# A change to a kernel

A Trainium2 kernel in raw Bass. Each change is traced through the code before it is run; then its result is given, and at the end why.

## The inputs

From the reference program:

~~~python
D_MODEL = 1024
BATCH = 1
SEQ = 1024
DEPTH = 1
DEC_BATCH = 1
DEC_SEQ = 1024
PAST_LEN = 128
MIX_WIDTH = D_MODEL
ATTN_WIDTH = MIX_WIDTH // 2
POOL_WIDTH = MIX_WIDTH - ATTN_WIDTH
HEAD_DIM = 64
N_HEADS = ATTN_WIDTH // HEAD_DIM
N_KV_HEADS = 2
GQA_GROUP = N_HEADS // N_KV_HEADS
KV_WIDTH = N_KV_HEADS * HEAD_DIM
ROT_PAIRS = HEAD_DIM // 4
ROPE_THETA = 10000.0
GRID_W = 64
Q_BLOCK = 128
POOL_WINDOWS = (2, 4, 8, 16)
N_POOL_GROUPS = len(POOL_WINDOWS)
POOL_GROUP_W = POOL_WIDTH // N_POOL_GROUPS
IN_WIDTH = ATTN_WIDTH + 2 * KV_WIDTH + POOL_WIDTH
N_EXPERTS = 16
CAPACITY_FACTOR = 2
D_FF = 2048
LN_EPS = 1e-5
RMS_EPS = 1e-6
ALPHA = (2.0 * DEPTH) ** 0.25
BETA = (8.0 * DEPTH) ** -0.25
kernel_name = "hybrid_attn_pool_ec_moe_encoder"
_drawn_inputs = setup_inputs
def setup_inputs(seed: int = 0) -> dict:
    key = jax.random.key(seed)
    ks = jax.random.split(key, 20)
    f32 = jnp.float32
    nrm = lambda k, shape, s: jax.random.normal(k, shape, f32) * s
    return {
        "x_prompt": jax.random.normal(ks[0], (BATCH, SEQ, D_MODEL), f32),
        "x_sample": jax.random.normal(ks[1], (DEC_BATCH, DEC_SEQ, D_MODEL), f32),
        "ln_in_g": 1.0 + nrm(ks[2], (D_MODEL,), 0.02),
        "ln_in_b": nrm(ks[3], (D_MODEL,), 0.02),
        "w_in": nrm(ks[4], (DEPTH, D_MODEL, IN_WIDTH), D_MODEL ** -0.5),
        "q_norm_g": 1.0 + nrm(ks[5], (DEPTH, HEAD_DIM), 0.02),
        "k_norm_g": 1.0 + nrm(ks[6], (DEPTH, HEAD_DIM), 0.02),
        "w_pool": nrm(ks[7], (DEPTH, N_POOL_GROUPS, POOL_GROUP_W, POOL_GROUP_W), POOL_GROUP_W ** -0.5),
        "pool_scale": 1.0 + nrm(ks[8], (DEPTH, POOL_WIDTH), 0.02),
        "w_out": nrm(ks[9], (DEPTH, MIX_WIDTH, D_MODEL), BETA * MIX_WIDTH ** -0.5),
        "ln1_g": 1.0 + nrm(ks[10], (DEPTH, D_MODEL), 0.02),
        "ln1_b": nrm(ks[11], (DEPTH, D_MODEL), 0.02),
        "w_router": nrm(ks[12], (DEPTH, D_MODEL, N_EXPERTS), D_MODEL ** -0.5),
        "w_gate": nrm(ks[13], (DEPTH, N_EXPERTS, D_MODEL, D_FF), D_MODEL ** -0.5),
        "w_up": nrm(ks[14], (DEPTH, N_EXPERTS, D_MODEL, D_FF), D_MODEL ** -0.5),
        "w_down": nrm(ks[15], (DEPTH, N_EXPERTS, D_FF, D_MODEL), BETA * D_FF ** -0.5),
        "ln2_g": 1.0 + nrm(ks[16], (DEPTH, D_MODEL), 0.02),
        "ln2_b": nrm(ks[17], (DEPTH, D_MODEL), 0.02),
    }
def setup_inputs(seed=0):
    import zlib
    import numpy as np
    out = dict(_drawn_inputs(seed))
    spreads = {}
    factors = {'ln_in_b': 2.867,
     'q_norm_g': 8.0,
     'k_norm_g': 8.0,
     'pool_scale': 7.677,
     'ln1_g': 2.688,
     'ln1_b': 2.755,
     'ln2_g': 2.855,
     'ln2_b': 2.874}
    for name, (base, spread) in spreads.items():
        noise = np.random.default_rng([zlib.crc32(name.encode()), seed]).standard_normal(out[name].shape)
        drawn = base * np.exp(spread * noise) if base else spread * noise
        out[name] = __import__('jax').numpy.asarray(drawn.astype(out[name].dtype))
    for name, factor in factors.items():
        out[name] = (out[name] * factor).astype(out[name].dtype)
    return out
~~~

## The kernel

This version passes the check below. Parts that the changes do not touch are left out, as marked.

~~~python
import numpy as np
from contextlib import ExitStack
import concourse.bass as bass
from concourse import mybir
def encoder_layer(nc, x, ln_in_g, ln_in_b, w_in, qk_gain, w_pool, pool_scale, w_out, ln1_g, ln1_b, w_router,
                  w_gate, w_up, w_down, ln2_g, ln2_b, rope_cos, rope_sin, pool_edge, eye, flip, out):
    f32, f32r, u32 = mybir.dt.float32, mybir.dt.float32r, mybir.dt.uint32
    ALU, ACT, AX = mybir.AluOpType, mybir.ActivationFunctionType, mybir.AxisListType
    P = 128
    TOK, D = x.shape
    GROUPS = 2
    SEQ = TOK // GROUPS
    KD = D // P
    HD = 64
    HEADS, KVH = 8, 2
# ... lines 16 to 18 left out
    WINDOWS = (2, 4, 8, 16)
    PAD = max(WINDOWS) // 2
    NW = len(WINDOWS)
    E, _, F = w_gate.shape
    KF = F // P
    CAP = 2 * SEQ // E
    LN_EPS, RMS_EPS, ALPHA = 1e-5, 1e-6, 2.0 ** 0.25
    TILES = TOK // P
    GT = SEQ // P
    def dram(name, shape, dt=f32):
        return nc.dram_tensor(name, shape, dt, kind="Internal").ap()
    xln_d = dram("xln_d", (TOK, D))
# ... lines 31 to 34 left out
    ut_d = dram("ut_d", (NW, P, TOK))
    h_d = dram("h_d", (TOK, D))
    acc_d = dram("acc_d", (TOK, D))
    ctx = ExitStack()
    with ctx:
        def sem(name):
            return ctx.enter_context(nc.semaphore(name))
        def alloc(stack):
            return lambda name, shape, dt=f32: stack.enter_context(nc.sbuf_tensor(name, shape, dt))
        def palloc(stack):
            return lambda name, shape, dt=f32: stack.enter_context(nc.psum_tensor(name, shape, dt))
# ... lines 46 to 54 left out
        gain_b = sb("gain_b", [P, 2, D])
# ... lines 56 to 63 left out
        W_RING = 3
        early = sb("early", [P, max(GT * (QC + 2 * HD), W_RING * D)])
# ... lines 66 to 68 left out
        wo_raw = early[:, 0:W_RING * D].rearrange("p (k c) -> p k c", c=D)
# ... lines 70 to 80 left out
        xin = sb("xin", [P, 2, D])
# ... lines 82 to 89 left out
        xln = sb("xln", [P, 2, D])
        qkv = sb("qkv", [P, 2, KVH, KVC])
        ust = sb("ust", [P, 2, NW, 2 * P])
# ... lines 93 to 101 left out
        SLOTS = KVH * GROUPS
        QH = HEADS // KVH
        PAIR_H = QH // 2
        mix_at = sb("mix_at", [P, KVH, PAIR_H, TOK])
        mix_pl = sb("mix_pl", [P, NW, TOK])
        sB = ExitStack()
        sb, pb = alloc(sB), palloc(sB)
        QB = 2 * P
        NQB = QH * SEQ // QB
        kd_h = sb("kd_h", [P, GT, P], f32r)
        kd_l = sb("kd_l", [P, GT, P], f32r)
        kt_h = sb("kt_h", [P, 2 * SEQ], f32r)
        kt_l = sb("kt_l", [P, 2 * SEQ], f32r)
        v_hl = sb("v_hl", [P, GT, P], f32r)
        q_hl = sb("q_hl", [P, 2, GT, P], f32r)
        qt_hl = sb("qt_hl", [P, 2, SEQ], f32r)
        prob = sb("prob", [P, 2, SEQ])
        pt_h = sb("pt_h", [P, 2, GT, QB], f32r)
# ... lines 120 to 126 left out
        upad = sb("upad", [P, SEQ + 2 * PAD])
        win_a = sb("win_a", [P, SEQ + 2 * PAD])
        win_b = sb("win_b", [P, SEQ + 2 * PAD])
        edge_t = sb("edge_t", [P, NW, 2, PAD])
        wp_sb = sb("wp_sb", [P, NW, P])
        psc = sb("psc", [P, NW])
        ps_s = [pb(f"ps_s{i}", [P, SEQ]) for i in range(2)]
# ... lines 134 to 136 left out
        sB.close()
        sc = ExitStack()
        sb, pb = alloc(sc), palloc(sc)
        KM = w_out.shape[0] // P
        wo_h = sb("wo_h", [P, KM, D], f32r)
        wo_l = sb("wo_l", [P, KM, D], f32r)
        wr_sb = sb("wr_sb", [P, KD, E])
        mx_h = sb("mx_h", [P, 2, KM, P], f32r)
        mx_l = sb("mx_l", [P, 2, KM, P], f32r)
        res = sb("res", [P, 2, D])
        hid = sb("hid", [P, 2, D])
        acc = sb("acc", [P, 2, D])
        ht = sb("ht", [P, KD, P])
        ps_o = [pb(f"ps_o{i}", [P, D]) for i in range(2)]
        ps_ht = pb("ps_ht", [P, KD, P])
        ps_l = pb("ps_l", [P, 512])
# ... lines 153 to 159 stand in the diff
        r_ready, c_var, c_sd, h_ready = sem("r_ready"), sem("c_var"), sem("c_sd"), sem("h_ready")
        h_st = [sem(f"h_st{i}") for i in range(2)]
        acc_st = [sem(f"acc_st{i}") for i in range(2)]
        acc_ready, ht_done, ht_ready, l_done, l_ready = (sem("acc_ready"), sem("ht_done"), sem("ht_ready"),
                                                         sem("l_done"), sem("l_ready"))
        se = ExitStack()
        sb, pb = alloc(se), palloc(se)
        RING = 4
        CHUNK = KD * 2 * P
        w_raw = sb("w_raw", [P, RING, CHUNK])
        w_h = sb("w_h", [P, RING, CHUNK], f32r)
        w_l = sb("w_l", [P, RING, CHUNK], f32r)
        C2 = GROUPS * CAP
        hh = sb("hh", [P, KF, C2], f32r)
        hl = sb("hl", [P, KF, C2], f32r)
        x_h = sb("x_h", [P, KD, C2], f32r)
        x_l = sb("x_l", [P, KD, C2], f32r)
        xg = sb("xg", [P, GROUPS, D])
        ysb = sb("ysb", [P, GROUPS, D])
# ... lines 179 to 183 left out
        ln_more = sb("ln_more", [P, LN_SLOTS - GROUPS - W_RING, D])
        ln_slot = ([xg[:, k, :] for k in range(GROUPS)] + [early[:, k * D:(k + 1) * D] for k in range(W_RING)]
                   + [ln_more[:, k, :] for k in range(LN_SLOTS - GROUPS - W_RING)])
# ... lines 187 to 192 left out
        HALF = SEQ // 2
        GOFF = E
# ... lines 195 to 212 left out
        ps_y = [pb(f"ps_y{i}", [P, D]) for i in range(GROUPS)]
# ... lines 214 to 242 left out
        LN_TURNS = ((0, 1, 2), (3, 4, 5), (6, 7))
        def x_bank(n, start):
            if not start:
                return ps_x[:, :, :]
            return ps_y[n // 2][:, (n % 2) * 512:(n % 2 + 1) * 512].rearrange("p (k t) -> p k t", t=P)
        def used(e, c):
            if c < NUP:
                return gu_done, GU * e + 3 * (c // 2) + (3 if c % 2 else 1)
            return dn_done, (KF // 2) * e + (c - NUP) + 1
        def landed(e, c):
            return W_ROUND * e + 16 * (2 * (c // RING) + 2 if c < NUP else 2 * (NUP // RING) + (c - NUP) // RING + 1)
        stage_over = sem("stage_over")
        ident_ready = sem("ident_ready")
        b_const, q_in, k_in, v_in = sem("b_const"), sem("q_in"), sem("k_in"), sem("v_in")
        k_hi, k_split, v_hi, v_split = sem("k_hi"), sem("k_split"), sem("v_hi"), sem("v_split")
        q_split = sem("q_split")
        s_done, max_ready, exp_ready, t_done = sem("s_done"), sem("max_ready"), sem("exp_ready"), sem("t_done")
# ... lines 260 to 266 stand in the diff
        NSTEP = QH * GT
        k_turn_at = {6: (0, 0), 8: (0, 1), 22: (1, 0), 24: (1, 1)}
        q_turn_at = {3: 0, 5: 1}
        def before_step(t, last):
            found = []
            if t in k_turn_at and not last:
                found.append(("K", *k_turn_at[t]))
            if t < NSTEP and t % GT in q_turn_at and not (last and t // GT + 1 == QH):
                found.append(("Q", (t // GT + 1) % QH, q_turn_at[t % GT]))
            return found
        def after_step(t, start):
            pv = t // 2 - 1 if t % 2 == 0 else None
            add = (t - 3) // 2 if t % 2 == 1 else None
            back = (t - 4) // 2 if t % 2 == 0 else None
            if back is not None and (back // (NQB // QH)) % 2 == 0:
                back = None
            return tuple(None if b is not None and (b < 0 and start or b >= NQB) else b for b in (pv, add, back))
        def turns_of(last):
            found = []
            for t in range(NSTEP + (3 if last else 0)):
# ... lines 287 to 319 left out
        def _(sp):
# ... lines 321 to 340 left out
            def load_k(s, first):
                rows = bass.ds(at(sp, s * SEQ), SEQ)
# ... lines 343 to 345 left out
            def load_v(s, first):
                rows = bass.ds(at(sp, s * SEQ), SEQ)
# ... lines 348 to 350 left out
            def load_q(s, first):
                rows = bass.ds(at(sp, s * SEQ), SEQ)
# ... lines 353 to 386 left out
                sp.wait_ge(xln_st[tt], 16 * PAIRS)
                sp.wait_ge(q_st[tt], 16 * PAIRS)
                sp.wait_ge(k_st[tt], 16 * PAIRS)
                sp.wait_ge(v_st[tt], 16 * PAIRS)
                sp.wait_ge(u_st[tt], 8 * PAIRS)
            for dst, src in ((ident2[0:HD, :], eye[0:HD, 0:HD]), (ident2[HD:P, :], eye[0:HD, 0:HD]),
                             (edge_t[:, :, :, :], pool_edge.rearrange("p (w s n) -> p w s n", w=NW, s=2)),
                             (wp_sb[:, :, :], w_pool.rearrange("w c d -> c w d")),
                             (psc[:, :], pool_scale)):
                sp.dma_start(dst, src).then_inc(b_const, 16)
            def stage_b(s, first, last_s):
                if not last_s:
                    load_k(s + 1, False)
                    load_v(s + 1, False)
                    load_q(s + 1, False)
            steps(sp, SLOTS, stage_b)
            sp.wait_ge(k_split, 2 * SLOTS)
# ... lines 404 to 412 stand in the diff
            stage_end(sp, 2)
            for k in range(2):
                sp.dma_start(res[:, k, :], xln_d[k * P:(k + 1) * P, :]).then_inc(res_in[k], 16)
            def stage_c(b, first, last_b):
                rows = [bass.ds(at(sp, (2 * b + k) * P), P) for k in range(2 if last_b else 4)]
                for sl in range(2):
                    i = 2 * b + sl
                    if not last_b:
                        sp.wait_ge(r_ready, 2 * i + 2)
                        sp.dma_start(res[:, sl, :], xln_d[rows[2 + sl], :]).then_inc(res_in[sl], 16)
                    sp.wait_ge(h_ready, i + 1)
                    sp.dma_start(h_d[rows[sl], :], hid[:, sl, :]).then_inc(h_st[sl], 16)
                    sp.wait_ge(acc_ready, i + 1)
                    sp.dma_start(acc_d[rows[sl], :], acc[:, sl, :]).then_inc(acc_st[sl], 16)
            steps(sp, TILES // 2, stage_c)
            for sl in range(2):
# ... lines 429 to 450 left out
            def stage_e(e, first, last_e):
                ex = bass.ds(e, 1)
                for c in range(NCHUNK):
                    if not (first and c < RING):
                        sp.wait_ge(w_lo, NCHUNK * e + c - RING + 1)
                    if c < NUP:
                        j, kh = divmod(c, 2)
# ... lines 458 to 467 left out
                    if last_e:
                        for move, i in LN_MOVES.get(c, ()):
# ... lines 470 to 476 left out
        def _(pe):
# ... lines 478 to 545 left out
            def scores(s, t, kt_at, early, q_number):
                h = t // GT
                keys = [bass.ds(at(pe, kt_at + c * 512), 512) for c in range(SEQ // 512)]
                if t % GT == 0:
                    pe.wait_ge(m_free, q_number + 1)
                if not early:
                    pe.wait_ge(exp_ready, NSTEP * s + t - 1)
                q = qt_hl[:, h % 2, (t % GT) * P:(t % GT + 1) * P]
                for c in range(SEQ // 512):
                    cols = slice(c * 512, (c + 1) * 512)
                    nc.tensor.matmul(ps_s[t % 2][:, cols], q, kt_h[:, keys[c]], start=True, stop=False)
                    last = nc.tensor.matmul(ps_s[t % 2][:, cols], q, kt_l[:, keys[c]], start=False, stop=True)
                last.then_inc(s_done, 1)
            for lo in range(2):
# ... lines 560 to 563 left out
                for c in range(GT):
                    last = nc.tensor.transpose(ps_s[lo][:, c * P:(c + 1) * P].bitcast(f32r), (kd_h, kd_l)[lo][:, c, :],
# ... lines 566 to 572 left out
            pe.wait_ge(b_const, 80)
            def stage_b(s, first, last_s):
                here = at(pe, (s % 2) * SEQ)
                there = at(pe, ((s + 1) % 2) * SEQ)
                def m_turn(what):
                    pe.wait_ge(m_free, turn_no(s, last_s, what))
                def transposes(t):
                    pe.wait_ge(exp_ready, NSTEP * s + t + 1)
                    for r in range(2):
                        if not (first and t == 0):
                            pe.wait_ge(pt_lo, 2 * (NSTEP * s + t) + r - 1)
# ... lines 584 to 587 left out
                def values(b):
                    pe.wait_ge(pt_lo, 2 * (NSTEP * s + 2 * b + 2))
                    if b == 0:
                        pe.wait_ge(v_split, s + 1)
                    if not (first and b == 0):
                        pe.wait_ge(o_ready, NQB * s + b)
# ... lines 594 to 597 left out
                    last.then_inc(pv_done, 1)
                def add_halves(b):
                    pe.wait_ge(o_ready, NQB * s + b + 1)
# ... lines 601 to 611 left out
                for t in range(NSTEP + (3 if last_s else 0)):
                    if t < NSTEP:
                        if t + 2 < NSTEP:
                            scores(s, t + 2, here, False, q_turn(s, first, last_s, (t + 2) // GT))
                        elif not last_s:
                            scores(s + 1, t + 2 - NSTEP, there, False, q_turn(s + 1, False, None, 0))
                        for what in before_step(t, last_s):
                            ahead = what[0] == "K" or what[1] == 0
                            through_m(turn_no(s, last_s, what), what, s + 1 if ahead else s)
                        transposes(t)
                    pv, add, bk = after_step(t, first)
                    if pv is not None:
                        values(pv)
                    if add is not None:
                        add_halves(add)
                    if bk is not None:
                        back(bk)
            steps(pe, SLOTS, stage_b)
            for n in range(GROUPS * NW):
# ... lines 631 to 637 stand in the diff
                last.then_inc(pm_done, 1)
            stage_end(pe, 2)
            def out_proj(i, sl, c, start, first_tile):
                if c == 0:
                    pe.wait_ge(mx_lo, i + 1)
                if not start:
                    pe.wait_ge(r_ready, 2 * i - 3 + c)
                for k in range(KM):
                    if first_tile and c == 0:
                        pe.wait_ge(wo_lo, k + 1)
                    cols = slice(c * 512, (c + 1) * 512)
                    for n, (a, w) in enumerate(((mx_h, wo_h), (mx_h, wo_l), (mx_l, wo_h))):
                        last = nc.tensor.matmul(ps_o[sl][:, cols], a[:, sl, k, :], w[:, k, cols],
                                                start=k == 0 and n == 0, stop=k == KM - 1 and n == 2)
                last.then_inc(o_done, 1)
            def h_transposes(i, sl, start):
                pe.wait_ge(h_ready, i + 1)
# ... lines 655 to 700 left out
            def x_round(e, n, start):
                g, r = divmod(n, KD // 4)
# ... lines 703 to 743 left out
            def stage_e(e, first, last_e):
# ... lines 745 to 750 left out
                for m in range(KF // 2):
# ... lines 752 to 757 left out
                    for kk, g in (((0, 0), (1, 0), (0, 1), (1, 1)) if own else ((0, 0), (0, 1), (1, 0), (1, 1))):
                        k = 2 * m + kk
                        tok = slice(g * CAP, (g + 1) * CAP)
                        for q, (a, w) in enumerate(((hh, w_h), (hh, w_l), (hl, w_h))):
                            for c2 in range(D // 512):
                                last = nc.tensor.matmul(
                                    ps_y[g][:, c2 * 512:(c2 + 1) * 512], a[:, k, tok],
                                    w[:, c % RING, kk * D + c2 * 512:kk * D + (c2 + 1) * 512],
# ... lines 766 to 776 left out
        def _(act):
# ... lines 778 to 782 left out
            def xt_hi_copy(j, hf, free):
                for tt in range(2):
# ... lines 785 to 787 left out
                    nc.scalar.activation(xt_h[:, hf, :, tt * P:(tt + 1) * P], ps_xt[tt][:, :, :], ACT.Copy).then_inc(xt_hi, 1)
            def squares(j, tt, start):
# ... lines 790 to 798 left out
                nc.scalar.activation(qkv[:, tt, :, KVC - HD:KVC],
                                     ps_kv[:, KVW:2 * KVW].rearrange("p (v c) -> p v c", c=HD), ACT.Copy).then_inc(v_ready, 1)
                act.wait_ge(ss_ready, i + 1)
                nc.scalar.activation(rn[:, tt, 0:HEADS + KVH], ss[:, tt, 0:HEADS + KVH], ACT.Sqrt,
                                     bias=eps[:, 1:2], scale=1.0 / HD).then_inc(rms_sd, 1)
            def u_copy(j, hf, cp, free, b):
# ... lines 805 to 807 left out
                nc.scalar.activation(ust[:, hf, 2 * cp:2 * cp + 2, :], ps_u[cp][:, :, :], ACT.Copy).then_inc(u_ready, 1)
# ... lines 809 to 824 left out
            def win_hi_copy(k):
                act.wait_ge(win_in[k % RAW], 16 * (k // RAW + 1))
                nc.scalar.activation(win_h[:, k, :], win_raw[k % RAW], ACT.Copy).then_inc(win_hi, 1)
# ... lines 828 to 834 left out
            nc.scalar.activation(ident_r[:, :], ident[:, :], ACT.Copy).then_inc(ident_ready, 1)
            steps(act, PAIRS // 2, stage_a)
            stage_end(act, 1)
            def k_hi_copy():
                act.wait_ge(k_in, 16)
                for d in range(2):
                    last = nc.scalar.activation(kd_h[:, :, d * HD:(d + 1) * HD], k_raw[:, :, :], ACT.Copy)
                last.then_inc(k_hi, 1)
            def v_hi_copy(s, first):
                act.wait_ge(v_in, 16 * s + 16)
                if not first:
                    act.wait_ge(pv_done, NQB * s)
                nc.scalar.activation(v_hl[:, :, 0:HD], v_raw[:, :, :], ACT.Copy).then_inc(v_hi, 1)
            def from_m(number, what, kt_at):
                act.wait_ge(m_full, number + 1)
                src = ps_m[:, :, :].rearrange("p c t -> p (c t)")
                if what[0] == "K":
                    _, lo, r = what
                    nc.scalar.activation((kt_h, kt_l)[lo][:, bass.ds(kt_at + r * 512, 512)], src, ACT.Copy).then_inc(m_free, 1)
                else:
                    _, h, r = what
                    last = nc.scalar.activation(qt_hl[:, h % 2, r * 512:(r + 1) * 512], src, ACT.Copy, scale=HD ** -0.5)
                    last.then_inc(m_free, 1)
            def exp(s, t, early):
                act.wait_ge(max_ready, NSTEP * s + t + 1)
                if not early:
                    act.wait_ge(t_done, 2 * (NSTEP * s + t - 1))
# ... lines 862 to 867 stand in the diff
                nc.scalar.activation((kt_h, kt_l)[lo][:, 0:SEQ], ps_s[lo][:, :], ACT.Copy).then_inc(kt_free, 1)
            for n, what in enumerate(first_turns):
                from_m(n, what, 0)
            v_hi_copy(0, True)
            exp(0, 0, True)
            exp(0, 1, True)
            def stage_b(s, first, last_s):
                def hi(t):
                    b = t // 2
                    for r in range(2):
                        act.wait_ge(t_done, 2 * (NSTEP * s + t) + r + 1)
                        if t % 2 == 0 and r == 0 and not (first and b < 2):
                            act.wait_ge(pv_done, NQB * s + b - 1)
                        nc.scalar.activation(pt_h[:, b % 2, 4 * r:4 * r + 4, (t % 2) * P:(t % 2 + 1) * P],
                                             ps_t[r][:, :, :], ACT.Copy).then_inc(pt_hi, 1)
                there = at(act, ((s + 1) % 2) * SEQ)
                col = at(act, s * SEQ + (s // 2) * (2 * SEQ))
                col_before = 0 if first else at(act, s * SEQ - SEQ + ((s - 1) // 2) * (2 * SEQ))
                mix = mix_at.rearrange("p v j t -> p (v j t)")
                for t in range(NSTEP + (3 if last_s else 0)):
                    if t < NSTEP:
                        for what in before_step(t, last_s):
                            from_m(turn_no(s, last_s, what), what, there)
                        hi(t)
                        if t + 2 < NSTEP:
                            exp(s, t + 2, False)
# ... lines 894 to 899 stand in the diff
                        if pv == -1:
                            v_hi_copy(s, False)
                    if bk is not None:
                        act.wait_ge(m_full, turn_no(s, last_s, ("back", bk)) + 1)
                        pair, qb = divmod(bk % NQB, GT)
                        off = pair * TOK + (qb % (GT // 2)) * QB
                        nc.scalar.activation(mix[:, bass.ds((col if bk >= 0 else col_before) + off, QB)],
                                             ps_m[:, 0:2, :].rearrange("p c t -> p (c t)"), ACT.Copy).then_inc(m_free, 1)
            steps(act, SLOTS, stage_b)
            def mix_hi(i, sl, start):
                if not start:
                    act.wait_ge(o_done, 2 * i - 2)
# ... lines 912 to 932 stand in the diff
                nc.scalar.activation(logits[:, bass.ds(i, 1), :], ps_l[:, 0:E].unsqueeze(1), ACT.Copy).then_inc(l_ready, 1)
            def ht_copy(i, start):
                act.wait_ge(ht_done, i + 1)
                if not start:
                    act.wait_ge(l_done, i)
                nc.scalar.activation(ht[:, :, :], ps_ht[:, :, :], ACT.Copy).then_inc(ht_ready, 1)
            def stage_c(b, first, last_b):
                for sl in range(2):
                    i = 2 * b + sl
                    if not (last_b and sl == 1):
                        mix_hi(i + 1, 1 - sl, first and sl == 0)
                    if not first:
                        logit_copy(i - 2)
                    if not (first and sl == 0):
                        ht_copy(i - 1, first)
                    act.wait_ge(c_var, i + 1)
# ... lines 949 to 954 left out
            def w_hi_copy(e, c, start):
# ... lines 956 to 958 left out
                nc.scalar.activation(w_h[:, c % RING, :], w_raw[:, c % RING, :], ACT.Copy).then_inc(w_hi, 1)
# ... lines 960 to 963 left out
            def x_hi_copy(e, n, start):
                g, r = divmod(n, KD // 4)
                act.wait_ge(xt_d, XR * e + n + 1)
                nc.scalar.activation(x_h[:, 4 * r:4 * r + 4, g * CAP:(g + 1) * CAP], x_bank(n, start), ACT.Copy).then_inc(x_hi, 1)
            for n in range(XR):
                x_hi_copy(0, n, True)
            def stage_e(e, first, last_e):
                def hidden_hi(j):
# ... lines 972 to 974 left out
                    nc.scalar.activation(hh[:, 2 * j:2 * j + 2, :].rearrange("p k t -> p (k t)"),
                                         ps_x[:, :, :].rearrange("p c t -> p (c t)"), ACT.Copy).then_inc(h_hi, 1)
                def ln_deviation(h):
                    act.wait_ge(f_var, LN_HALF * (h + 1))
                    half = slice(LN_HALF * h, LN_HALF * (h + 1))
                    nc.scalar.activation(fminus[:, half, :], fmv[:, half, 0:1], ACT.Copy, scale=-1.0)
                    nc.scalar.activation(fsd[:, half, :], fmv[:, half, 1:2], ACT.Sqrt, bias=eps[:, 0:1]).then_inc(f_sd, 1)
                    act.drain()
# ... lines 983 to 1015 left out
                if not last_e:
                    act.wait_ge(dn_done, (KF // 2) * (e + 1))
                    for g in range(GROUPS):
                        if not first:
                            act.wait_ge(scat[g], 16 * e)
                        nc.scalar.activation(ysb[:, g, :], ps_y[g][:, :], ACT.Identity,
                                             scale=gate_w8[:, bass.ds(e + g * GOFF, 1)]).then_inc(y_ready, 1)
# ... lines 1023 to 1027 left out
        def _(dve):
# ... lines 1029 to 1031 left out
            def split_w(k):
                dve.wait_ge(win_hi, k + 1)
                nc.vector.tensor_tensor(win_l[:, k, :], win_raw[k % RAW], win_h[:, k, :].bitcast(f32),
                                        ALU.subtract).then_inc(win_lo, 1)
            def ln_in_stats(j):
                for tt in range(2):
# ... lines 1038 to 1040 left out
                    dve.drain()
                    nc.vector.bn_aggr(mv[:, tt, :], bst[:, tt, :, :]).then_inc(var_ready, 1)
            def ln_in_apply(j, start):
                for tt in range(2):
# ... lines 1045 to 1049 left out
                    nc.vector.scalar_tensor_tensor(xln[:, tt, :], xin[:, tt, :], mv[:, tt, 0:1], gain_b[:, 0, :],
                                                   ALU.subtract, ALU.mult)
                    dve.drain()
                    nc.vector.scalar_tensor_tensor(xln[:, tt, :], xln[:, tt, :], rs[:, tt, :], gain_b[:, 1, :],
                                                   ALU.mult, ALU.add).then_inc(xln_ready, 1)
            def xt_lo_sub(j, hf):
                for tt in range(2):
                    dve.wait_ge(xt_hi, 2 * j + tt + 1)
                    nc.vector.tensor_tensor(xt_l[:, hf, :, tt * P:(tt + 1) * P], ps_xt[tt][:, :, :],
                                            xt_h[:, hf, :, tt * P:(tt + 1) * P].bitcast(f32), ALU.subtract).then_inc(xt_lo, 1)
            def rms_norm(j, tt, start):
# ... lines 1061 to 1066 left out
                dve.drain()
                if not start:
                    dve.wait_ge(roped, i - 1)
                nc.vector.tensor_tensor(qn[:, tt, 0:AW].rearrange("p (h c) -> p h c", c=HD),
                                        ps_q[:, :].rearrange("p (h c) -> p h c", c=HD),
                                        rn[:, tt, 0:HEADS].unsqueeze(2).to_broadcast([P, HEADS, HD]), ALU.mult)
                nc.vector.tensor_tensor(qn[:, tt, AW:QKW].rearrange("p (h c) -> p h c", c=HD),
                                        ps_kv[:, 0:KVW].rearrange("p (h c) -> p h c", c=HD),
                                        rn[:, tt, HEADS:H].unsqueeze(2).to_broadcast([P, KVH, HD]),
                                        ALU.mult).then_inc(qn_ready, 1)
# ... lines 1077 to 1090 left out
            for k in range(W_EARLY):
                split_w(k)
            xt_lo_sub(0, 0)
            for k in range(W_EARLY, KD):
                split_w(k)
            steps(dve, PAIRS // 2, stage_a)
            stage_end(dve, 1)
            def k_lo_sub():
                dve.wait_ge(k_hi, 1)
                for d in range(2):
                    nc.vector.tensor_tensor(kd_l[:, :, d * HD:(d + 1) * HD], k_raw[:, :, :],
                                            kd_h[:, :, d * HD:(d + 1) * HD].bitcast(f32), ALU.subtract).then_inc(k_split, 1)
            def v_lo_sub(s):
                dve.wait_ge(v_hi, s + 1)
                nc.vector.tensor_tensor(v_hl[:, :, HD:2 * HD], v_raw[:, :, :], v_hl[:, :, 0:HD].bitcast(f32),
                                        ALU.subtract).then_inc(v_split, 1)
            def row_max(s, t):
# ... lines 1108 to 1113 stand in the diff
            v_lo_sub(0)
            def stage_b(s, first, last_s):
                def lo(t):
                    b = t // 2
                    for r in range(2):
                        dve.wait_ge(pt_hi, 2 * (NSTEP * s + t) + r + 1)
                        cols = slice((t % 2) * P, (t % 2 + 1) * P)
                        nc.vector.tensor_tensor(pt_l[:, b % 2, 4 * r:4 * r + 4, cols], ps_t[r][:, :, :],
                                                pt_h[:, b % 2, 4 * r:4 * r + 4, cols].bitcast(f32), ALU.subtract).then_inc(pt_lo, 1)
                for t in range(NSTEP + (3 if last_s else 0)):
                    if t < NSTEP:
                        if t + 2 < NSTEP:
                            row_max(s, t + 2)
                        elif not last_s:
                            row_max(s + 1, t + 2 - NSTEP)
# ... lines 1129 to 1134 stand in the diff
                        j = (2 * add) % (2 * GT)
                        nc.vector.reciprocal(rinv[:, j:j + 2], rsum[:, j:j + 2])
                        dve.drain()
                        dve.wait_ge(m_full, turn_no(s, last_s, ("add", add)) + 1)
                        nc.vector.tensor_tensor(at_tok[:, i:i + 2, (h % 2) * HD:(h % 2 + 1) * HD], ps_m[:, 0:2, 0:HD],
                                                rinv[:, j:j + 2].unsqueeze(2).to_broadcast([P, 2, HD]),
                                                ALU.mult).then_inc(m_free, 1)
            steps(dve, SLOTS, stage_b)
            def mix_lo(i, sl):
                cols = bass.ds(at(dve, i * P), P)
                dve.wait_ge(mx_hi, i + 1)
                nc.vector.tensor_tensor(mx_l[:, sl, 0:NW, :], mix_at.rearrange("p v j t -> p (v j) t")[:, :, cols],
# ... lines 1147 to 1157 stand in the diff
                for sl in range(2):
                    i = 2 * b + sl
                    if not (last_b and sl == 1):
                        mix_lo(i + 1, 1 - sl)
                    dve.wait_ge(res_in[sl], 16 * b + 16)
                    if not first:
                        dve.wait_ge(h_st[sl], 16 * b)
                        dve.wait_ge(ht_done, i - 1)
                        dve.wait_ge(acc_ready, i - 1)
                    for c in range(2):
                        cols = slice(c * 512, (c + 1) * 512)
                        dve.wait_ge(o_done, 2 * i + c + 1)
                        nc.vector.scalar_tensor_tensor(hid[:, sl, cols], res[:, sl, cols], ALPHA, ps_o[sl][:, cols],
                                                       ALU.mult, ALU.add).then_inc(r_ready, 1)
                        dve.wait_ge(r_ready, 2 * i + c + 1)
                        nc.vector.bn_stats(bst[:, sl, c, :], hid[:, sl, cols])
                    dve.drain()
# ... lines 1175 to 1177 left out
                    nc.vector.scalar_tensor_tensor(hid[:, sl, :], hid[:, sl, :], mv[:, sl, 0:1], gain_b[:, 0, :],
                                                   ALU.subtract, ALU.mult)
                    dve.drain()
                    nc.vector.scalar_tensor_tensor(hid[:, sl, :], hid[:, sl, :], rs[:, sl, :], gain_b[:, 1, :],
                                                   ALU.mult, ALU.add).then_inc(h_ready, 1)
# ... lines 1183 to 1185 left out
            dve.drain()
            nc.vector.tensor_tensor(logits[:, :, :], logits[:, :, :], lmax[:, :].unsqueeze(2).to_broadcast([P, TILES, E]),
                                    ALU.subtract).then_inc(d_exp, 1)
            dve.wait_ge(d_exp, 2)
            nc.vector.reduce_sum(lsum[:, :], logits[:, :, :], axis=AX.X)
            dve.drain()
            nc.vector.reciprocal(lsum[:, :], lsum[:, :])
            dve.drain()
            by_half = lambda a: a.rearrange("p (q t) e -> p q t e", t=HT)
            nc.vector.tensor_tensor(soft.rearrange("p t (q e) -> p q t e", e=E), by_half(logits[:, :, :]),
                                    by_half(lsum[:, :].unsqueeze(2).to_broadcast([P, TILES, E])),
                                    ALU.mult).then_inc(d_aff, 1)
            dve.wait_ge(d_step, 1)
            nc.vector.tensor_copy(aff[:, :], ps_y[0][0:ROWS, 0:HALF])
            def w_lo_sub(e, c):
                dve.wait_ge(w_hi, NCHUNK * e + c + 1)
                nc.vector.tensor_tensor(w_l[:, c % RING, :], w_raw[:, c % RING, :], w_h[:, c % RING, :].bitcast(f32),
                                        ALU.subtract).then_inc(w_lo, 1)
            for r in range(CAP // 8):
                cols = slice(8 * r, 8 * r + 8)
                dve.drain()
                nc.vector.max(top_v[:, cols], aff[:, :])
                dve.drain()
# ... lines 1209 to 1211 left out
            dve.drain()
# ... lines 1213 to 1221 left out
            nc.vector.scalar_tensor_tensor(idx_diff[:, :, :], a_at, float(HALF), b_at, ALU.subtract, ALU.subtract)
            dve.drain()
            nc.vector.tensor_tensor(idx_diff[:, :, :], idx_diff[:, :, :], first_wins[:, :, :], ALU.mult)
            dve.drain()
            for g in range(GROUPS):
                last = nc.vector.scalar_tensor_tensor(idx_t[:, g * E:(g + 1) * E], b_at[:, g, :], float(g * SEQ + HALF),
                                                      idx_diff[:, g, :], ALU.add, ALU.add)
            last.then_inc(top_ready, 1)
            def x_lo_sub(e, n, start):
                g, r = divmod(n, KD // 4)
                dve.wait_ge(x_hi, XR * e + n + 1)
                dst = (slice(None), slice(4 * r, 4 * r + 4), slice(g * CAP, (g + 1) * CAP))
                nc.vector.tensor_tensor(x_l[dst], x_bank(n, start), x_h[dst].bitcast(f32), ALU.subtract).then_inc(x_lo, 1)
            for n in range(XR):
                x_lo_sub(0, n, True)
            def stage_e(e, first, last_e):
                def hidden_lo(j):
                    dve.wait_ge(h_hi, FBLK * e + j + 1)
                    nc.vector.tensor_tensor(hl[:, 2 * j:2 * j + 2, :].rearrange("p k t -> p (k t)"),
                                            ps_x[:, :, :].rearrange("p c t -> p (c t)"),
                                            hh[:, 2 * j:2 * j + 2, :].rearrange("p k t -> p (k t)").bitcast(f32),
                                            ALU.subtract).then_inc(h_split, 1)
                def ln_stats(*tiles):
                    for i in tiles:
# ... lines 1246 to 1248 left out
                        dve.drain()
                        nc.vector.bn_aggr(fmv[:, i, :], bst[:, i % 2, :, :]).then_inc(f_var, 1)
                def ln_inverse(h):
# ... lines 1252 to 1254 left out
                    dve.drain()
                def ln_scale(*tiles):
                    for i in tiles:
                        dve.wait_ge(f_centred, i + 1)
                        nc.vector.scalar_tensor_tensor(ln_slot[i % LN_SLOTS], ln_slot[i % LN_SLOTS], frs[:, i, :],
                                                       gain_b[:, 0, :], ALU.mult, ALU.mult).then_inc(f_scaled, 1)
                for j in range(FBLK):
# ... lines 1262 to 1264 left out
                    for g in range(GROUPS):
# ... lines 1266 to 1269 left out
                        nc.vector.tensor_tensor(hf[:, j % 2, g, :], sg[:, g, :], ps_gu[n % 3][:, 1, :],
                                                ALU.mult).then_inc(hf_ready, 1)
# ... lines 1272 to 1296 left out
            for g in range(GROUPS):
                dve.wait_ge(own_in[g], 16)
                dve.wait_ge(own_done[g], 1)
                for c in range(2):
                    cols = slice(c * 512, (c + 1) * 512)
                    gate = gate_w8[:, g * GOFF + E - 1:g * GOFF + E]
                    nc.vector.scalar_tensor_tensor(ysb[:, g, cols], ps_y[g][:, cols], gate, ysb[:, g, cols],
                                                   ALU.mult, ALU.add).then_inc(own_sum, 1)
                    dve.wait_ge(own_sum, 2 * g + c + 1)
                    nc.vector.bn_stats(bst[:, g, c, :], ysb[:, g, cols])
                dve.drain()
                nc.vector.bn_aggr(mv[:, g, :], bst[:, g, :, :]).then_inc(own_var, 1)
                dve.drain()
                nc.vector.scalar_tensor_tensor(ysb[:, g, :], ysb[:, g, :], mv[:, g, 0:1], gain_b[:, 0, :],
                                               ALU.subtract, ALU.mult)
                dve.wait_ge(own_sd, g + 1)
                nc.vector.reciprocal(rs[:, g, :], sd[:, g, :])
                dve.drain()
                nc.vector.scalar_tensor_tensor(ysb[:, g, :], ysb[:, g, :], rs[:, g, :], gain_b[:, 1, :],
                                               ALU.mult, ALU.add).then_inc(own_ready, 1)
        @block.gpsimd
        def _(pool):
            pool.wait_ge(rope_in, 48)
            def stage_a(b, first, last_b):
                for hf in range(2):
                    j = 2 * b + hf
                    start = first and hf == 0
                    for tt in range(2):
# ... lines 1325 to 1330 left out
                        nc.gpsimd.tensor_tensor(qn[:, tt, :], qn[:, tt, :], qkg[:, :], ALU.mult)
                        pool.drain()
                        for s in range(2):
                            sn = sin_t[:, bass.ds(i, 1), :].rearrange("p t (a s c) -> p t a s c", s=2, c=16)[:, :, :, s, :]
                            nc.gpsimd.tensor_tensor(r4[:, :, :, s, :], q4[:, :, :, 1 - s, :],
                                                    sn.to_broadcast([P, H, 2, 16]), ALU.mult)
                        pool.drain()
                        cs = cos_t[:, bass.ds(i, 1), :]
                        nc.gpsimd.tensor_tensor(qn3, qn3, cs.to_broadcast([P, H, HD]), ALU.mult)
                        pool.drain()
# ... lines 1341 to 1350 left out
            def split_q(n):
                s, h = divmod(n, QH)
                pool.wait_ge(q_in, 16 * s + 16)
                if n >= 2:
                    s2, h2 = divmod(n - 2, QH)
                    pool.wait_ge(m_full, q_turn(s2, s2 == 0, s2 == SLOTS - 1, h2) + 1)
                q = q_raw[:, :, h * HD:(h + 1) * HD]
                nc.gpsimd.tensor_copy(q_hl[:, n % 2, :, 0:HD], q)
                pool.drain()
                nc.gpsimd.tensor_tensor(q_hl[:, n % 2, :, HD:P], q, q_hl[:, n % 2, :, 0:HD].bitcast(f32),
                                        ALU.subtract).then_inc(q_split, 1)
            def split_k(s):
# ... lines 1363 to 1369 left out
                pool.drain()
                for d in range(2):
                    nc.gpsimd.tensor_tensor(kd_l[:, :, d * HD:(d + 1) * HD], k_raw[:, :, :],
                                            kd_h[:, :, d * HD:(d + 1) * HD].bitcast(f32), ALU.subtract).then_inc(k_split, 1)
            def pool_window(n):
                g, w = divmod(n, NW)
                if n:
                    pool.wait_ge(m_ready, n)
                pool.dma_start(upad[:, PAD:PAD + SEQ], ut_d[w, :, g * SEQ:(g + 1) * SEQ]).then_inc(u_in, 16)
                pool.wait_ge(u_in, 16 * n + 16)
                src, n_in, width = upad, SEQ + 2 * PAD, 1
                for k in range(w + 1):
                    dst = (win_a, win_b)[k % 2]
                    n_in -= width
                    nc.gpsimd.tensor_tensor(dst[:, 0:n_in], src[:, 0:n_in], src[:, width:width + n_in], ALU.add)
                    pool.drain()
                    src, width = dst, 2 * width
                a = PAD - width // 2
                win = src[:, a:a + SEQ]
                for side, c in enumerate((slice(0, PAD), slice(SEQ - PAD, SEQ))):
                    nc.gpsimd.tensor_tensor(win[:, c], win[:, c], edge_t[:, w, side, :], ALU.mult)
                pool.drain()
                nc.gpsimd.tensor_scalar(win, win, 1.0 / width, None, ALU.mult)
                pool.drain()
                nc.gpsimd.tensor_tensor(mix_pl[:, w, g * SEQ:(g + 1) * SEQ], win, upad[:, PAD:PAD + SEQ],
                                        ALU.subtract).then_inc(m_ready, 1)
            split_q(0)
            split_q(1)
            pool.wait_ge(b_const, 80)
            nc.gpsimd.memset(upad[:, 0:PAD], 0.0)
            nc.gpsimd.memset(upad[:, PAD + SEQ:], 0.0)
            for n in range(2, SLOTS * QH):
                if n % QH == 2 and n // QH + 1 < SLOTS:
                    split_k(n // QH + 1)
                split_q(n)
                if n % 2 == 1 and n // 2 <= GROUPS * NW:
                    pool_window(n // 2 - 1)
            pool_window(GROUPS * NW - 1)
            stage_end(pool, 2)
            def stage_c(b, first, last_b):
                for sl in range(2):
# ... lines 1411 to 1414 left out
                    nc.gpsimd.tensor_tensor(acc[:, sl, :], hid[:, sl, :], alpha[:, 0:1].to_broadcast([P, D]),
                                            ALU.mult).then_inc(acc_ready, 1)
# ... lines 1417 to 1419 left out
            for c in range(RING):
                pool.wait_ge(w_hi, c + 1)
                nc.gpsimd.tensor_tensor(w_l[:, c, :], w_raw[:, c, :], w_h[:, c, :].bitcast(f32), ALU.subtract).then_inc(w_lo, 1)
            pool.wait_ge(top_ready, 2)
            def gather(e, start):
# ... lines 1425 to 1428 left out
                pool.drain()
# ... lines 1430 to 1433 left out
            def scatter(e):
                for g in range(GROUPS):
                    nc.gpsimd.tensor_copy(idx_e[:, g:g + 1], idx_t[:, bass.ds(e + g * GOFF, 1)])
                pool.drain()
                pool.wait_ge(y_ready, GROUPS * (e + 1))
                nc.gpsimd.tensor_tensor(idx_s[:, :], idx_e[:, :], no_shift[:, :], ALU.add)
                pool.drain()
# ... lines 1441 to 1455 left out
            pool.drain()
# ... lines 1457 to 1466 left out
            pool.drain()
# ... lines 1468 to 1474 left out
_INS = ["x", "ln_in_g", "ln_in_b", "w_in", "qk_gain", "w_pool", "pool_scale", "w_out", "ln1_g", "ln1_b", "w_router",
        "w_gate", "w_up", "w_down", "ln2_g", "ln2_b", "rope_cos", "rope_sin", "pool_edge", "eye", "flip"]
def lay_out(x_prompt, x_sample, ln_in_g, ln_in_b, w_in, q_norm_g, k_norm_g, w_pool, pool_scale, w_out,
# ... lines 1478 to 1494 left out
    return {
        "x": np.concatenate([x_prompt[0], x_sample[0]], axis=0),
        "ln_in_g": rows(ln_in_g), "ln_in_b": rows(ln_in_b), "w_in": w_in[0], "qk_gain": rows(gains),
        "w_pool": w_pool[0], "pool_scale": np.ascontiguousarray(pool_scale[0].reshape(4, 128).T), "w_out": w_out[0],
# ... lines 1499 to 1519 left out
~~~

## The check

Each version is built for the chip and then run in the instruction-level simulator with its race detector on. The run must end, and the outputs must be finite and agree with the reference within bounds. A version can fail by a data race, a semaphore race, a deadlock, NaN or inf, wrong values, a read of memory that it has not written, or a refusal by the build. The simulator fills memory that was never written with NaN and refuses most reads of bytes that still belong to an earlier tile.

## Change 1, to the kernel above

~~~diff
--- before.py
+++ after.py
@@ -153,7 +153,10 @@
         sc.close()
         keep.close()
         c_const = sem("c_const")
-        wo_in = [sem(f"wo_in{i}") for i in range(W_RING)]
+        WO_SLOTS = W_RING + 3
+        WO_EARLY = 3
+        wo_slot = [wo_raw[:, i, :] for i in range(W_RING)] + [a[:, 0:D] for a in (upad, win_a, win_b)]
+        wo_in = [sem(f"wo_in{i}") for i in range(WO_SLOTS)]
         wo_hi, wo_lo = sem("wo_hi"), sem("wo_lo")
         res_in = [sem(f"res_in{i}") for i in range(2)]
         mx_hi, mx_lo, o_done = sem("mx_hi"), sem("mx_lo"), sem("o_done")
@@ -260,7 +263,8 @@
         pt_hi, pt_lo, pv_done, o_ready = sem("pt_hi"), sem("pt_lo"), sem("pv_done"), sem("o_ready")
         m_full, m_free = sem("m_full"), sem("m_free")
         kt_full, kt_free = sem("kt_full"), sem("kt_free")
-        u_in, m_ready, pm_done, pl_ready = sem("u_in"), sem("m_ready"), sem("pm_done"), sem("pl_ready")
+        u_in, m_ready, pm_done = sem("u_in"), sem("m_ready"), sem("pm_done")
+        pl_act, pl_dve = sem("pl_act"), sem("pl_dve")
         def stage_end(eng, n):
             eng.drain().then_inc(stage_over, 1)
             eng.wait_ge(stage_over, 5 * n)
@@ -404,9 +408,12 @@
             sp.wait_ge(v_split, SLOTS)
             sp.wait_ge(q_split, QH * SLOTS)
             for k in range(KM):
-                if k >= W_RING:
-                    sp.wait_ge(wo_lo, k - W_RING + 1)
-                sp.dma_start(wo_raw[:, k % W_RING, :], w_out[k * P:(k + 1) * P, :]).then_inc(wo_in[k % W_RING], 16)
+                if k == W_RING:
+                    sp.wait_ge(m_ready, GROUPS * NW)
+                if k >= WO_SLOTS:
+                    sp.wait_ge(wo_lo, k - WO_SLOTS + 1)
+                sp.dma_start(wo_slot[k % WO_SLOTS], w_out[k * P:(k + 1) * P, :]).then_inc(wo_in[k % WO_SLOTS], 16)
+            sp.wait_ge(pv_done, NQB * SLOTS)
             for dst, src in ((wr_sb[:, :, :], w_router.rearrange("(k p) e -> p k e", p=P)),
                              (gain_b[:, 0, :], ln1_g), (gain_b[:, 1, :], ln1_b)):
                 sp.dma_start(dst, src).then_inc(c_const, 16)
@@ -631,7 +638,7 @@
                 g, w = divmod(n, NW)
                 pe.wait_ge(m_ready, n + 1)
                 if n >= 2:
-                    pe.wait_ge(pl_ready, n - 1)
+                    pe.wait_ge((pl_act, pl_dve)[n % 2], n // 2)
                 for c in range(SEQ // 512):
                     last = nc.tensor.matmul(ps_s[n % 2][:, c * 512:(c + 1) * 512], wp_sb[:, w, :],
                                             mix_pl[:, w, g * SEQ + c * 512:g * SEQ + (c + 1) * 512], start=True, stop=True)
@@ -862,6 +869,9 @@
                 i = t % (2 * GT)
                 nc.scalar.activation(prob[:, t % 2, :], ps_s[t % 2][:, :], ACT.Exp, bias=nmax[:, t % 2:t % 2 + 1],
                                      accum_out=rsum[:, i:i + 1]).then_inc(exp_ready, 1)
+            def wo_hi_copy(k):
+                act.wait_ge(wo_in[k % WO_SLOTS], 16 * (k // WO_SLOTS + 1))
+                nc.scalar.activation(wo_h[:, k, :], wo_slot[k % WO_SLOTS], ACT.Copy).then_inc(wo_hi, 1)
             k_hi_copy()
             for lo in range(2):
                 act.wait_ge(kt_full, lo + 1)
@@ -894,6 +904,9 @@
                         elif not last_s:
                             exp(s + 1, t + 2 - NSTEP, False)
                     pv, add, bk = after_step(t, first)
+                    if last_s and t == NSTEP:
+                        for k in range(WO_EARLY):
+                            wo_hi_copy(k)
                     if pv is not None:
                         act.wait_ge(pv_done, NQB * s + pv + 1)
                         nc.scalar.activation(o_hl[:, pv % 2, :], ps_pv[:, 0:QB], ACT.Copy).then_inc(o_ready, 1)
@@ -912,21 +925,19 @@
                 cols = bass.ds(at(act, i * P), P)
                 nc.scalar.activation(mx_h[:, sl, 0:NW, :], mix_at.rearrange("p v j t -> p (v j) t")[:, :, cols], ACT.Copy)
                 nc.scalar.activation(mx_h[:, sl, NW:KM, :], mix_pl[:, :, cols], ACT.Copy).then_inc(mx_hi, 1)
-            def wo_hi_copy(k):
-                act.wait_ge(wo_in[k % W_RING], 16 * (k // W_RING + 1))
-                nc.scalar.activation(wo_h[:, k, :], wo_raw[:, k % W_RING, :], ACT.Copy).then_inc(wo_hi, 1)
-            for n in range(GROUPS * NW):
+            act.wait_ge(b_const, 80)
+            wo_after = {0: (3,), 2: (4, 5), 4: (6, 7)}
+            for n in range(0, GROUPS * NW, 2):
                 g, w = divmod(n, NW)
+                if g == 1 and w == 2:
+                    act.wait_ge(pl_dve, NW // 2)
+                    act.drain()
+                    mix_hi(0, 0, True)
                 act.wait_ge(pm_done, n + 1)
-                act.wait_ge(b_const, 80)
                 nc.scalar.activation(mix_pl[:, w, g * SEQ:(g + 1) * SEQ], ps_s[n % 2][:, :], ACT.Identity,
-                                     scale=psc[:, w:w + 1]).then_inc(pl_ready, 1)
-                if n < KM:
-                    wo_hi_copy(n)
-            for k in range(GROUPS * NW, KM):
-                wo_hi_copy(k)
-            act.drain()
-            mix_hi(0, 0, True)
+                                     scale=psc[:, w:w + 1]).then_inc(pl_act, 1)
+                for k in wo_after.get(n, ()):
+                    wo_hi_copy(k)
             stage_end(act, 2)
             def logit_copy(i):
                 act.wait_ge(l_done, i + 1)
@@ -1108,6 +1119,10 @@
                 dve.wait_ge(s_done, NSTEP * s + t + 1)
                 nc.vector.reduce_max(nmax[:, t % 2:t % 2 + 1], ps_s[t % 2][:, :], axis=AX.X,
                                      negate=True).then_inc(max_ready, 1)
+            def wo_lo_sub(k):
+                dve.wait_ge(wo_hi, k + 1)
+                nc.vector.tensor_tensor(wo_l[:, k, :], wo_slot[k % WO_SLOTS], wo_h[:, k, :].bitcast(f32),
+                                        ALU.subtract).then_inc(wo_lo, 1)
             k_lo_sub()
             row_max(0, 0)
             row_max(0, 1)
@@ -1129,6 +1144,9 @@
                         lo(t)
                         if t == 1 and not first:
                             v_lo_sub(s)
+                    if last_s and t == NSTEP:
+                        for k in range(WO_EARLY - 1):
+                            wo_lo_sub(k)
                     _, add, _ = after_step(t, first)
                     if add is not None:
                         h, i = (add % NQB) // (GT // 2), (2 * add) % GT
@@ -1147,11 +1165,22 @@
                                         mx_h[:, sl, 0:NW, :].bitcast(f32), ALU.subtract)
                 nc.vector.tensor_tensor(mx_l[:, sl, NW:KM, :], mix_pl[:, :, cols],
                                         mx_h[:, sl, NW:KM, :].bitcast(f32), ALU.subtract).then_inc(mx_lo, 1)
-            for k in range(KM):
-                dve.wait_ge(wo_hi, k + 1)
-                nc.vector.tensor_tensor(wo_l[:, k, :], wo_raw[:, k % W_RING, :], wo_h[:, k, :].bitcast(f32),
-                                        ALU.subtract).then_inc(wo_lo, 1)
+            def pool_scale_up(n):
+                g, w = divmod(n, NW)
+                dve.wait_ge(pm_done, n + 1)
+                nc.vector.tensor_scalar(mix_pl[:, w, g * SEQ:(g + 1) * SEQ], ps_s[n % 2][:, :], psc[:, w:w + 1], None,
+                                        ALU.mult).then_inc(pl_dve, 1)
+            dve.wait_ge(b_const, 80)
+            pool_scale_up(1)
+            wo_lo_sub(2)
+            wo_lo_sub(3)
+            pool_scale_up(3)
+            wo_lo_sub(4)
+            pool_scale_up(5)
+            for k in range(5, KM):
+                wo_lo_sub(k)
             mix_lo(0, 0)
+            pool_scale_up(7)
             stage_end(dve, 2)
             dve.wait_ge(c_const, 48)
             def stage_c(b, first, last_b):
~~~

### Trace

1. The hunks in order.
 - Setup: six staging slots, `wo_slot` = three `wo_raw` slots plus `upad`, `win_a`, `win_b`; six `wo_in` semaphores; `pl_ready` becomes `pl_act` and `pl_dve`.
 - SP: waits on `m_ready`, `wo_lo` and `pv_done` around the `w_out` and constant loads.
 - PE: projection `n` waits on one of two semaphores for bank pair `ps_s[n % 2]`.
 - ACT: `wo_hi_copy` moves up, and three copies run at `t == NSTEP` of the last slot. The even projections stay here, and `mix_hi(0, 0, True)` moves before n=6.
 - DVE: `wo_lo_sub` is named, with two early calls. `pool_scale_up` takes the odd projections, and `mix_lo` precedes the last of them.

2. Constants: SEQ=1024, GT=8, QH=4, NSTEP=32, NQB=4*1024/256=16, SLOTS=4, KM=8, NW=4, WO_SLOTS=6. A slot needs D=1024 columns; `upad` has 1024+16=1040. The slices fit and are f32, like `wo_raw`.

3. SP ring. k=0..2 go into `early` after the unchanged split waits. k=3 waits `m_ready` 8, then 3, 4, 5 fill the pool buffers. k=6 waits `wo_lo` 1 and refills slot 0; k=7 waits `wo_lo` 2 and refills slot 1. `wo_lo` k+1 follows `wo_hi` k+1, so both readers of the slot are done. `wo_in[0]` reaches 16, then 32, and the consumer asks `16 * (6 // 6 + 1)` = 32. The second DMA is issued only after the first was consumed, so their increments cannot mix.

4. Does Pool still use `upad`, `win_a` or `win_b` at `m_ready` 8? The eighth increment is on the last `tensor_tensor` of `pool_window(7)`, and every earlier window operation is followed by `pool.drain()`. The Trainium skill's GPSIMD page says completion needs all eight cores and landed writes. No later window exists. This closes.

5. The early `wo_h` writes fall on live stage B memory, because `sc` is allocated after `sB.close()`. In KiB from the common base: `kd_h` 0-4, `kd_l` 4-8, `kt_h` 8-16, `kt_l` 16-24, `v_hl` 24-28, `q_hl` 28-36, `qt_hl` 36-44, `prob` 44-52, `pt_h` 52-68. `wo_h` is 0-32 and `wo_l` 32-64. Then come `wr_sb` 64-64.5, `mx_h` 64.5-72.5, `mx_l` 72.5-80.5.

6. `wo_hi_copy(0..2)` at t=32 writes 0-12: `kd_h`, `kd_l` and the first half of `kt_h`. The last K transposes ran in slot 2, and ACT waited their `m_full` in `from_m`. Pool's last split is covered by SP's `k_split` 8 and then `wo_in`. Slot 3 uses `here` = 1024, the second half; the first half was last read by the scores of slot 2. Even slot 3's scores are complete, since ACT passed `max_ready` for t=31. No fault.

7. `wo_lo_sub(0)` writes 32-36, which is `q_hl[:, 1]`. Its last reader is the Q turn for head 3, before step 21; ACT waited its `m_full` before signalling `wo_hi`. `wo_lo_sub(1)` writes 36-40, `qt_hl[:, 0]`, read by the scores of head 2 up to t=23, and DVE has waited `s_done` through t=31. Both are ordered.

8. Later copies: `wo_hi_copy(3)` to `(5)` cover the rest of `kt_h` and `kt_l`; 6 covers `v_hl`; 7 covers `q_hl[:, 0]`. `wo_lo_sub(2)` covers `qt_hl[:, 1]`; 3 and 4 cover `prob`; 5 to 7 cover 52-64 of `pt_h`. All follow a `pm_done` wait on their engine, or on ACT through `wo_hi`. The TensorE page says matmuls complete in program order, so `pm_done` 1 follows all value matmuls and transposes.

9. Are `upad`, `win_a`, `win_b` or `psc` overwritten by a pre-barrier `sc` write? Those writes end at 80.5 KiB. The shown `sB` tensors before line 120 already reach 68. `pt_l`, used with the same indexing as `pt_h`, is allocated somewhere in left-out lines; lines 120 to 126 are the likely place, adding 16 KiB to give 84. Its exact declaration is not printed. `res`, `hid` and `acc` are written only after `stage_end`, by which time all slots are consumed.

10. `wr_sb` at 64-64.5 lies in `pt_h`. Formerly the ring's waits held this load back; now `wo_lo` 2 would not. The new `pv_done` wait is 16*4=64, the total count, after the last `pt_h` reads by PE. DVE's reads precede through `pt_lo`. `gain_b` belonged to stage A and is idle here.

11. Bank reuse: n=2 waits `pl_act` 1 (n=0 read), n=3 `pl_dve` 1 (n=1), n=6 `pl_act` 3 (n=4), n=7 `pl_dve` 3 (n=5). ACT reads only `ps_s[0]` and DVE only `ps_s[1]`, each two whole banks. The PSUM page's collision rule is therefore kept. For n=0 and 1, the old exp reads are closed by PE's `exp_ready` waits.

12. Is there a deadlock at t=32? ACT waits `wo_in[0..2]`, which needs `v_split` 4 (DVE at t=1), `k_split` 8 and `q_split` 16 (Pool, whose last Q wait is a turn of slot 3 already served). DVE waits `wo_hi` 1 and 2, given by ACT before its `pv_done` wait. DVE reaches t=32 after add 14, whose `o_ready` came at ACT t=30. No cycle.

13. Tail order. ACT: n0, wo3, n2, wo4, wo5, n4, wo6, wo7, mix_hi, n6. DVE: n1, lo2, lo3, n3, lo4, n5, lo5, lo6, lo7, mix_lo, n7.
 - `wo_hi` 4 needs slot 3, which needs only Pool's eighth window; Pool never waits for scaling.
 - lo3 follows wo3; n3 gives `pl_dve` 2; lo4 follows wo4.
 - wo6 needs SP's `wo_lo` 1, given at t=32.
 - mix_hi needs `pl_dve` 2, given before lo4.
 - PE n7 needs `pl_dve` 3, from n5, before lo5. Every wait is met.

14. `mix_hi(0, 0, True)` reads columns 0:128 of all four windows, group 0: n=0 and 2 on ACT (covered by `act.drain()`), n=1 and 3 on DVE (`pl_dve` 2). The attention part was written by ACT before the drain. The target 64.5-68.5 is old `pt_h`, free as in step 8.

15. `mix_lo(0, 0)` rereads DVE's own n=3 result without a drain. The vector page warns that a same-engine read-after-write is not safe by itself. `dve.wait_ge(mx_hi, i + 1)` closes it: `mx_hi` 1 comes after ACT waited `pl_dve` 2. Group 1 results of n=6 and n=7 are first read after `stage_end`, which drains each engine.

16. Legality: VectorE may read PSUM and take an fp32 `[P, 1]` scalar; `psc[:, w:w + 1]` is loaded, and DVE now waits `b_const` 80. The `tensor_scalar` argument form matches Pool's. The product is the same as ACT's Identity with scale. `wo_lo` and `wo_hi` still total 8, matching `out_proj`'s `k + 1`.

17. Forecast: no fault follows from the printed lines. The riskiest accesses are the early weight writes over stage B's tiles, closed by `from_m`'s `m_full` wait and the `s_done`/`max_ready` chain, and the loads into `upad`, `win_a`, `win_b`, closed by `sp.wait_ge(m_ready, GROUPS * NW)`. What remains is the unprinted allocations. A pass is expected.

Verdict before the run: it passes the check (chance of passing: 90 in 100).

### Result

The version passed the check. It also gave the right result on a Trainium2 chip.

## Why change 1 passed

A near version failed with a data race:

~~~text
RaceCondition: Single-core race (core 0)
WRITE(wr_sb) without proper synchronization with prior op READ(pt_h) which is PE instruction #4595, but this WRITE is only synchronized with PE instructions through #4586. The current op is SDMA packets on HWDGE queue of SP (qSPDynamicHW) engines 0,1,2,3,4,5,6,7,8,9,10,11,12,13,14,15 (#119 on engine 0).
Prior Instruction I-5526 :  PE Matmult out=[dt.float32@ps_pv_set:[[512, 128], [1, 256]]] in=[dt.float32r@pt_h_set+3072:[[4096, 128], [1, 256]], dt.float32r@v_hl_set+512:[[1024, 128], [1, 128]]] start_tensor_calc=False stop_tensor_calc=False tile_size=(128, 128) tile_position=(0, 0) 
[cut]
~~~

From that version to this one:

~~~diff
--- before.py
+++ after.py
@@ -414,4 +414,5 @@
                     sp.wait_ge(wo_lo, k - WO_SLOTS + 1)
                 sp.dma_start(wo_slot[k % WO_SLOTS], w_out[k * P:(k + 1) * P, :]).then_inc(wo_in[k % WO_SLOTS], 16)
+            sp.wait_ge(pv_done, NQB * SLOTS)
             for dst, src in ((wr_sb[:, :, :], w_router.rearrange("(k p) e -> p k e", p=P)),
                              (gain_b[:, 0, :], ln1_g), (gain_b[:, 1, :], ln1_b)):
~~~

The riskiest spot is the load of `wr_sb`. In f32 bytes per partition from the common base, `pt_h` occupies 52-68 KiB and `wr_sb` 64-64.5 KiB.

With six slots, the last ring wait is `wo_lo` 2 (k=7). The change issues those two subtractions at `t == NSTEP` of the last slot, before anything on that path requires `values(15)` to have finished. `m_ready` 8 is given by Pool, whose last `m_full` wait, in `split_q(15)`, is for a Q turn early in the last slot, long before `values(15)`. So nothing in the loop orders SP behind the last value matmuls.

`sp.wait_ge(pv_done, NQB * SLOTS)` does. It asks for 16*4 = 64, the full count. PE's `values` waits on `pt_lo`, so DVE's reads are earlier too.

The near version differs only by lacking this line. Its message names WRITE(`wr_sb`) against a PE Matmult reading `pt_h_set+3072`. Counted in elements, that is buffer 1, chunk 4 (2048+1024), which starts at 52+12 = 64 KiB, exactly on `wr_sb`. The write was ordered only through PE #4586, and the read is #4595.

Before the change, k=7 waited for `wo_lo` 5. That followed the fifth `wo_hi`, which ACT issued after a `pm_done` wait, and so after every value matmul. The deciding rule, that nothing ordered the write after the read, comes from the message and the code.

The trace in hindsight. Step 10 decided it: it put `wr_sb` inside `pt_h`, saw that "now `wo_lo` 2 would not" hold the load back, and closed this with 16*4 = 64. The near run confirms the overlap.

Step 9 says "Those writes end at 80.5 KiB". Before the barrier only slot 0 of `mx_l` is written, so they end at 76.5.

Step 14 says "The target 64.5-68.5 is old `pt_h`". `pt_h` ends at 68, and the last 0.5 KiB falls on a tensor whose declaration is left out.

Step 9's 84 KiB for `pt_l` was a guess from left-out lines. The pass settles for the simulator that no unordered overlap there was reported, and the chip run gave the right result.

To carry over. When a staging ring is deepened or its consumers are moved earlier, recheck every later DMA that relied on the ring's last wait for its ordering, and overlay its target's bytes on the tiles of the stage still running.
